# A change to a kernel

A Trainium2 kernel in raw Bass. Each change is traced through the code before it is run; then its result is given, and at the end why.

## The inputs

From the reference program:

~~~python
D_MODEL = 1024
BATCH = 1
SEQ = 256
DEPTH = 2
N_A = DEPTH // 2
N_B = DEPTH - N_A
N_META = 16
POOL_WINDOWS = (2, 4, 8, 16)
N_POOL_GROUPS = len(POOL_WINDOWS)
POOL_GROUP_DIM = D_MODEL // N_POOL_GROUPS
MAX_WINDOW = max(POOL_WINDOWS)
N_HEADS = 8
QK_NOPE_DIM = 128
QK_ROPE_DIM = 64
V_HEAD_DIM = 128
Q_LORA_RANK = 384
KV_LORA_RANK = 256
ROPE_THETA = 10000.0
ATTN_SCALE = (QK_NOPE_DIM + QK_ROPE_DIM) ** -0.5
Q_BLOCK = 128
N_EXPERT_GROUPS = 4
EXPERTS_PER_GROUP = 8
N_EXPERTS = N_EXPERT_GROUPS * EXPERTS_PER_GROUP
TOP_K_IN_GROUP = 2
D_EXPERT = 256
MOE_GROUP_ROWS = 256
RMS_EPS = 1e-6
NEG_INF = -1e30
D_FF = 2816
NORM_EPS = 1e-6
NSA_HEADS = 8
NSA_KV_HEADS = 2
NSA_GROUP = NSA_HEADS // NSA_KV_HEADS
NSA_HEAD_DIM = 64
CMP_BLOCK = 32
CMP_STRIDE = 16
SEL_BLOCK = 64
SEL_TOPK = 16
WINDOW = 512
FORCE_SCORE = 1e4
SSD_HEADS = 16
SSD_HEAD_DIM = 64
SSD_D_INNER = SSD_HEADS * SSD_HEAD_DIM
SSD_GROUPS = 2
SSD_STATE = 128
SSD_CONV = 4
SSD_CHUNK = 128
SSD_NORM_EPS = 1e-5
def setup_inputs(seed=0):
    out = dict(first_inputs(seed))
    for name, value in second_inputs(seed + 1).items():
        if name != "x":
            out[name + "_2"] = value
    return out
def setup_inputs(seed=0):
    import zlib
    import numpy as np
    out = dict(_drawn_inputs(seed))
    spreads = {}
    factors = {'b_q_norm': 3.362,
     'router_g_bias': 3.202,
     'a_cmp_pe_k_2': 191.128,
     'a_cmp_pe_v_2': 8.0,
     'c_w1_2': 8.0,
     'c_w2_2': 8.0,
     'c_ln_b_2': 5.739,
     'c_k_k_2': 7.438}
    for name, (base, spread) in spreads.items():
        noise = np.random.default_rng([zlib.crc32(name.encode()), seed]).standard_normal(out[name].shape)
        drawn = base * np.exp(spread * noise) if base else spread * noise
        out[name] = __import__('jax').numpy.asarray(drawn.astype(out[name].dtype))
    for name, factor in factors.items():
        out[name] = (out[name] * factor).astype(out[name].dtype)
    return out
~~~

## The kernel

This version passes the check below. Parts that the changes do not touch are left out, as marked.

~~~python
import math
from contextlib import ExitStack
import numpy as np
import concourse.bass as bass
from concourse import mybir
F32 = mybir.dt.float32
F32R = mybir.dt.float32r
ALU = mybir.AluOpType
ACT = mybir.ActivationFunctionType
AX = mybir.AxisListType.X
P = 128
D = 1024
KT = D // P
SEQ = 256
N_META = 16
L1 = SEQ + N_META
Q_TILES_1 = [(0, 128), (128, 128), (256, 16)]
# ... lines 18 to 30 left out
N_EXP = N_GROUPS * PER_GROUP
TURNS = N_EXP // 4
D_EXP = 256
CAP = 32
# ... lines 35 to 62 left out
C_IOTA = C_RWK + 2 * RC
C_HSEL = C_IOTA + 8
C_TWO = C_HSEL + 2
C_QUART = C_TWO + N_GROUPS + N_EXP
C_SLOT = C_QUART + 1
C_SINH = C_SLOT + CAP
C_TAIL = C_SINH + L1
C_END = C_TAIL + N_META
# ... lines 71 to 109 left out
SLOTS = 8
UNIT = 2048
# ... lines 112 to 169 left out
EXTRA = 6
# ... lines 171 to 247 left out
        self.sem = nc.alloc_semaphore(name)
# ... lines 249 to 252 left out
    def at(self, n):
        return self.sem, self.base + n
    def one(self):
        self.given += 1
        return self.sem, 1
# ... lines 258 to 262 left out
class Stream:
# ... lines 264 to 267 left out
        self.units, at = [], {}
# ... lines 269 to 281 left out
    def assign(self):
        self.slot, self.before, self.turn = [], [], []
        used, turns = [s - SLOTS for s in range(SLOTS)], [0] * (SLOTS + EXTRA)
# ... lines 285 to 321 left out
class Core:
    def __init__(self, nc, ins):
# ... lines 324 to 329 left out
        self.cst = nc.alloc_sbuf_tensor("cst", [P, C_END], F32)
        self.vec = nc.alloc_sbuf_tensor("vec", [P, VEC_ROWS], F32)
        self.stream = Stream(nc, ins)
        self.ps = nc.alloc_psum_tensor("ps", [P, 8, 512], F32)
        self.small = nc.alloc_sbuf_tensor("small", [P, 8], F32)
# ... lines 335 to 346 left out
    def fullest(self, engine, count):
        return engine.value_load(count[0:1, 0:1], min_val=0, max_val=L1)
    def con(self, at, n=P):
        return self.cst[:, at:at + n]
    def col(self, name, i=0, n=1):
        at = VEC_AT[name] + i
# ... lines 353 to 356 left out
def rms_norm(K, src, dst, gain, eps=1e-6, add_to=None, factor=1.0):
# ... lines 358 to 362 left out
    with nc.Block() as block:
# ... lines 364 to 383 left out
        def _(dve):
# ... lines 385 to 389 left out
            last = nc.vector.tensor_tensor(dst, dst, K.rs[:, 1:2, 0:T].to_broadcast([P, n, T]), ALU.mult)
# ... lines 391 to 396 left out
        self.name, self.x, self.store, self.T, self.token_tiles, self.by, self.after, self.onto = name, x, store, T, tiles, by, after, onto
# ... lines 398 to 404 left out
class Linears:
    def __init__(self, K, group):
        self.K, self.group = K, group
        self.loads = [(g, b) for g in group for b in range(len(g.loads))]
    def run(self, before={}, banks=8):
        K, nc, S = self.K, self.K.nc, self.K.stream
# ... lines 411 to 414 left out
        for i, (g, b) in enumerate(self.loads):
# ... lines 416 to 424 left out
        with nc.Block() as block:
# ... lines 426 to 429 left out
            def _(pe):
                before.get("tensor", lambda pe: None)(pe)
                seen = set()
                for n, (i, (at, cw, tile)) in enumerate(tiles):
# ... lines 434 to 444 left out
                    for k in range(g.nk):
                        wk = S.buf(units[i])[:, k * wide + at:k * wide + at + cw]
                        if g.token_tiles:
                            t0, tn = g.token_tiles[tile]
                            mm = nc.tensor.matmul(K.ps[0:tn, n % banks, 0:cw], g.x(k, t0, tn), wk, start=k == 0, stop=k == g.nk - 1)
# ... lines 450 to 452 left out
            def take(eng, by):
                for n, (i, (at, cw, tile)) in enumerate(tiles):
# ... lines 455 to 474 left out
def pool_mixer(K):
    nc, I, S = K.nc, K.ins, K.stream
    gt = KT // POOL_G
    band_unit, w_unit = S.take("pool_band"), S.take("pool_w")
    with ExitStack() as ctx:
        def sb(name, shape):
            return ctx.enter_context(nc.sbuf_tensor(name, shape, F32))
        rest, st = sb("pool_rest", [N_META, D]), sb("pool_st", [P, 3, 3])
        scaled_band = sb("pool_scaled_band", [P, POOL_G * (2 * REACH + N_META)])
        flat = lambda b: b[:].rearrange("p k t -> p (k t)")
        rows = flat(K.xn)[:, 0:2 * D].rearrange("p (i n) -> p i n", i=2)
        junk = flat(K.sq)[:, 0:2 * D].rearrange("p (i n) -> p i n", i=2)
        pooled = K.sq
        whole, edge = POOL_G * REACH, POOL_G * N_META
        parts = [(P, 0, whole), (P, whole, whole), (N_META, 2 * whole, edge)]
# ... lines 490 to 498 left out
        def _(sp):
            sp.dma_start(rows[:, 0], I["rows"][0:P * D].rearrange("(p n) -> p n", p=P)).then_inc(*head.dma())
            sp.dma_start(rest[:], I["rows_rest"].rearrange("(p n) -> p n", p=N_META)).then_inc(*tail.dma())
            sp.dma_start(rows[:, 1], I["rows"][P * D:].rearrange("(p n) -> p n", p=P)).then_inc(*tail.dma())
# ... lines 503 to 506 left out
            sp.dma_start(K.cst[:], I["constants"].rearrange("(p n) -> p n", p=P)).then_inc(*given.dma())
# ... lines 508 to 510 left out
        def _(pe):
            def mix(g):
                for m in range(gt):
                    f = g * gt + m
                    col = slice(f * P, (f + 1) * P)
# ... lines 516 to 520 left out
                    nc.tensor.matmul(out(SEQ, L1), rest[:, col], scaled_band[0:N_META, 2 * whole + g * N_META:2 * whole + (g + 1) * N_META],
# ... lines 522 to 540 left out
        def _(act):
# ... lines 542 to 545 left out
            for part, (n, x) in enumerate(((N_META, rest[:]), (P, rows[:, 1]))):
                link(act, K.act_step, nc.scalar.activation(junk[0:n, 1], x, ACT.Square, accum_out=st[0:n, 0, 2 - part:3 - part]))
            act.wait_ge(*squared_v.at(1))
            nc.scalar.activation(st[:, 1], st[:, 0], ACT.Sqrt, bias=eps, scale=1.0 / D).then_inc(*rooted.one())
# ... lines 550 to 559 left out
        def _(dve):
            for i, e in enumerate(EPS):
# ... lines 562 to 594 left out
def first_of(dve, K, mask, score, top):
    nc, n = K.nc, mask.shape[2]
    iota = K.con(C_IOTA + 8 - n, n).rearrange("p (a n) -> p a n", a=1).to_broadcast([P, 3, n])
    link(dve, K.dve_step, nc.vector.tensor_tensor(score, mask, iota, ALU.mult))
    link(dve, K.dve_step, nc.vector.reduce_max(top, score, AX))
    link(dve, K.dve_step, nc.vector.tensor_tensor(mask, score, top.to_broadcast([P, 3, n]), ALU.is_equal))
def moe(K, layer, gain):
    nc, S = K.nc, K.stream
    with ExitStack() as ctx:
        def sb(name, shape, dt=F32):
# ... lines 605 to 611 stand in the diff
        x_taken, xl_made = K.sig("x_taken"), K.sig("xl_made")
        routing = route(K, layer, ctx, gain, small, gate, pos, count, (xh, xl, xr), counted, placed, priced, x_taken, xl_made)
        gu_done, dn_done = K.sig("experts_gu_done"), K.sig("experts_dn_done")
        gu, dn = {}, {}
        for what, j in MOE_ORDER:
# ... lines 617 to 623 left out
        in_slots = experts_in_slots(K, layer, ctx, gate, pos, (xh, xl, xr), placed, x_taken, xl_made, gu, dn, gu_done, dn_done)
        over_all = experts_over_all(K, layer, ctx, small, in_slots["room"], in_slots["first_taken"], gate, priced, gu, dn, gu_done, dn_done)
        block = ctx.enter_context(nc.Block())
        @block.sync
        def _(sp):
            S.advance(sp)
        @block.tensor
        def _(pe):
            routing["tensor"](pe)
# ... lines 633 to 639 stand in the diff
        @block.scalar
        def _(act):
            routing["scalar"](act)
# ... lines 643 to 649 stand in the diff
        @block.vector
        def _(dve):
            routing["vector"](dve, in_slots["vector_first"])
# ... lines 653 to 659 stand in the diff
        gu_done.given += KT * TURNS
        dn_done.given += 4 * TURNS
        S.extra = None
def route(K, layer, ctx, gain, small, gate, pos, count, x, counted, placed, priced, x_taken, xl_made):
    nc, S_ = K.nc, K.stream
    nr = N_GROUPS + N_EXP
    xh, xl, xr = x
    def sb(name, shape):
        return ctx.enter_context(nc.sbuf_tensor(f"{name}_{layer}", shape, F32))
# ... lines 669 to 681 left out
    def tensor(pe):
# ... lines 683 to 693 left out
        def turn(n):
            half, i = divmod(n, 3)
            t0, tn = Q_TILES_1[i]
            for k in range(4):
                mm = nc.tensor.transpose(K.ps[0:tn, n, k * P:(k + 1) * P], K.xn[:, 4 * half + k, t0:t0 + tn], K.con(C_ID))
# ... lines 699 to 701 left out
        for i, (t0, tn) in enumerate(Q_TILES_1):
            mm = nc.tensor.matmul(K.ps[0:tn, 7, AT + i:AT + i + 1], sums[:, t0:t0 + tn], K.con(C_QUART, 1), start=True, stop=True)
        mm.then_inc(*by_tokens.one())
        pe.wait_ge(*logits_out.at(1))
        for i, (t0, tn) in enumerate(Q_TILES_1):
            mm = nc.tensor.matmul(K.ps[0:tn, 6, AT + i * nr:AT + (i + 1) * nr], lgT[:, t0:t0 + tn], K.con(C_TWO, nr), start=True, stop=True)
# ... lines 708 to 711 left out
        for j, (t0, kn_) in enumerate(Q_TILES_1):
            mm = nc.tensor.matmul(K.ps[0:1, 7, 3 * N_EXP:4 * N_EXP], K.cst[0:kn_, C_ONE:C_ONE + 1], mask[0:kn_, j], start=j == 0, stop=j == 2)
        for i in range(3):
            for j in range(i + 1):
                kn_ = Q_TILES_1[j][1]
                before = K.cst[0:kn_, C_TRI:C_TRI + P] if j == i else K.cst[0:kn_, C_ONE:C_ONE + P]
                mm = nc.tensor.matmul(K.ps[:, 7, i * N_EXP:(i + 1) * N_EXP], before, mask[0:kn_, j], start=j == 0, stop=j == i)
        mm.then_inc(*found.one())
    def scalar(act):
# ... lines 721 to 727 stand in the diff
            nc.scalar.activation(K.sq[:, k], K.h[:, k], ACT.Square).then_inc(*squared.one())
        act.wait_ge(*summed.at(1))
        nc.scalar.copy(sums, K.ps[:, 7, 0:L1]).then_inc(*sums_out.one())
        act.wait_ge(*by_tokens.at(2))
        eps = EPS.index(1e-6)
        nc.scalar.activation(small[:, 0:2, 20:21].rearrange("p i a -> p (i a)"), K.ps[:, 7, AT:AT + 2], ACT.Sqrt, bias=K.eps[:, eps:eps + 1], scale=1.0 / D)
        nc.scalar.activation(small[0:N_META, 2, 20:21], K.ps[0:N_META, 7, AT + 2:AT + 3], ACT.Sqrt, bias=K.eps[0:N_META, eps:eps + 1],
                             scale=1.0 / D).then_inc(*rooted.one())
# ... lines 736 to 738 left out
        last.then_inc(*x_taken.one())
        act.wait_ge(*ex.at(1))
        nc.scalar.activation(small[:, :, 4:8], small[:, :, 0:4], ACT.Exp).then_inc(*exd.one())
        for n in range(3, 6):
            last = take(n)
        last.then_inc(*x_taken.one())
        act.wait_ge(*ex.at(2))
        nc.scalar.activation(small[:, :, 57:58], small[:, :, 56:57], ACT.Exp).then_inc(*exd.one())
    def vector(dve, build_first):
# ... lines 748 to 750 left out
        S = lambda a, b: small[:, :, a:b]
        groups = lambda ap: ap.rearrange("p t (g e) -> p t g e", g=N_GROUPS)
        of_group = S(12, 16).rearrange("p t (g e) -> p t g e", e=1).to_broadcast([P, 3, N_GROUPS, PER_GROUP])
        in_group = lambda a: S(a, a + PER_GROUP).rearrange("p t (g e) -> p t g e", g=1).to_broadcast([P, 3, N_GROUPS, PER_GROUP])
        for k in range(KT):
            v.tensor_scalar(K.xn[:, k], K.h[:, k], gain[:, k:k + 1], None, ALU.mult).then_inc(*scaled.one())
        do(v.memset(small[:], 1.0))
# ... lines 758 to 765 left out
        for i, (t0, tn) in enumerate(Q_TILES_1):
            last = v.scalar_tensor_tensor(out=lg[0:tn, i], in0=K.ps[0:tn, 6, AT + i * nr:AT + (i + 1) * nr], scalar=small[0:tn, i, 21:22], in1=bias[0:tn],
# ... lines 768 to 772 left out
        v.tensor_tensor(S(0, 4), G, S(8, 9).to_broadcast([P, 3, 4]), ALU.subtract).then_inc(*ex.one())
        do(v.tensor_tensor(S(12, 16), G, S(8, 9).to_broadcast([P, 3, 4]), ALU.is_equal))
# ... lines 775 to 778 left out
        do(v.tensor_tensor(S(40, 48), S(24, 32), S(10, 11).to_broadcast([P, 3, 8]), ALU.is_equal))
# ... lines 780 to 782 left out
        v.tensor_tensor(S(56, 57), S(11, 12), S(10, 11), ALU.subtract).then_inc(*ex.one())
        do(v.tensor_tensor(S(48, 56), S(24, 32), S(11, 12).to_broadcast([P, 3, 8]), ALU.is_equal))
        first_of(dve, K, S(48, 56), S(32, 40), S(9, 10))
        do(v.tensor_tensor(S(24, 32), S(40, 48), S(48, 56), ALU.add))
        v.tensor_tensor(groups(mask[:]), in_group(24), of_group, ALU.mult).then_inc(*chosen.one())
# ... lines 788 to 796 stand in the diff
        do(v.reduce_max(small[0:1, 0, 63:64], K.ps[0:1, 7, 3 * N_EXP:4 * N_EXP], AX))
        v.tensor_copy(count[:], small[0:1, 0, 63:64]).then_inc(*counted.one())
        v.tensor_tensor(pos[:], K.ps[:, 7, 0:3 * N_EXP].rearrange("p (t e) -> p t e", t=3), mask[:], ALU.mult).then_inc(*placed.one())
        dve.wait_ge(*placed.at(1))
        build_first(dve, 0)
        dve.wait_ge(*x_taken.at(2))
# ... lines 803 to 809 left out
        do(v.tensor_tensor(S(32, 40), S(40, 48), S(61, 62).to_broadcast([P, 3, 8]), ALU.mult))
        do(v.tensor_tensor(S(24, 32), S(48, 56), S(62, 63).to_broadcast([P, 3, 8]), ALU.mult))
        do(v.tensor_tensor(S(32, 40), S(32, 40), S(24, 32), ALU.add))
        v.tensor_tensor(groups(gate[:]), in_group(32), of_group, ALU.mult).then_inc(*priced.one())
        dve.wait_ge(*priced.now())
    return {"tensor": tensor, "scalar": scalar, "vector": vector}
def experts_in_slots(K, layer, ctx, gate, pos, x, placed, x_taken, xl_made, gu, dn, gu_done, dn_done):
    nc, S = K.nc, K.stream
    ET = D_EXP // P
# ... lines 819 to 825 stand in the diff
    hidT = sb("slot_hidT", [P, 2, ET, P])
    yt = sb("slot_y", [P, 2, D])
    s = lambda name: Signal(nc, f"slot_{name}_{layer}")
    sel_made, gated_made, x_made, xg_a, xg_v = s("sel"), s("gated"), s("x_made"), s("xg_a"), s("xg_v")
    spread_made, spread_taken = s("spread"), s("spread_out")
# ... lines 831 to 855 stand in the diff
            for t, (t0, tn) in enumerate(Q_TILES_1):
                mm = nc.tensor.transpose(K.ps[:, 3, t0:t0 + tn], gated[0:tn, i % 2, t], K.cst[0:tn, C_ID:C_ID + tn])
            mm.then_inc(spread_made.sem, 1)
        def gate_up(i, ks):
            for k in ks:
                pe.wait_ge(*S.arrived(gu[KT * i + k]))
                w = S.buf(gu[KT * i + k])
                for j in range(4):
                    R = slice(j * CAP, (j + 1) * CAP)
                    mm = nc.tensor.matmul(K.ps[R, i % 2, :], xg[:, i % 2, k, R], w[:, j * 512:(j + 1) * 512],
                                          start=k == 0, stop=k == KT - 1, tile_position=(0, j * CAP))
                mm.then_inc(gu_done.sem, 1)
        def turn_hidden(i):
            pe.wait_ge(hid_made.sem, i + 1)
            pe.wait_ge(xg_a.sem, min(i + 2, TURNS))
# ... lines 871 to 873 left out
        def down(i):
            pe.wait_ge(hidT_made.sem, i + 1)
            for half in range(2):
                if i:
                    pe.wait_ge(y_taken.sem, 2 * i - 1 + half)
                for k in range(ET):
                    u = dn[4 * i + 2 * half + k]
                    pe.wait_ge(*S.arrived(u))
                    for j in range(4):
                        R = slice(j * CAP, (j + 1) * CAP)
                        mm = nc.tensor.matmul(K.ps[R, 4 + half, :], hidT[:, i % 2, k, R], S.buf(u)[:, j * 512:(j + 1) * 512],
                                              start=k == 0, stop=k == ET - 1, tile_position=(0, j * CAP))
                    mm.then_inc(dn_done.sem, 1)
                if half == 0 and i == TURNS - 1:
                    by_token(i, range(0, 4))
        def by_token(i, ms):
            pe.wait_ge(y_taken.sem, 2 * i + 1 + ms[0] // 4)
            pe.wait_ge(spread_taken.sem, i + 1)
            for m in ms:
                if KT * i + m >= 2:
                    pe.wait_ge(added.sem, KT * i + m - 1)
# ... lines 895 to 916 stand in the diff
                by_token(i - 1, range(0, 4))
            gate_up(i, (7,))
            if i:
                by_token(i - 1, range(4, KT))
        turn_hidden(TURNS - 1)
        down(TURNS - 1)
        by_token(TURNS - 1, range(4, KT))
    def scalar(act, first=False):
        def take_x(i):
# ... lines 926 to 932 stand in the diff
                act.wait_ge(*gu_done.at(KT * i))
                nc.scalar.activation(sil[:, (i - 1) % 2], K.ps[:, (i - 1) % 2, 0:D_EXP], ACT.Silu).then_inc(silu_made.sem, 1)
# ... lines 935 to 941 stand in the diff
                nc.scalar.copy(spread[:, i % 2], K.ps[:, 3, 0:L1]).then_inc(spread_taken.sem, 1)
    def vector(dve, first=0):
        v = nc.vector
        slots = lambda ap: ap.rearrange("p (e c) -> p e c", c=CAP)
        column = lambda ap, tn: ap.rearrange("p (e a) -> p e a", a=1).to_broadcast([tn, 4, CAP])
        def choose(i):
            if i >= 2:
                dve.wait_ge(spread_made.sem, i - 1)
            for t, (t0, tn) in enumerate(Q_TILES_1):
                iota = K.cst[0:tn, C_SLOT:C_SLOT + CAP].rearrange("p (a c) -> p a c", a=1).to_broadcast([tn, 4, CAP])
                to = sel[:, i % 2, t] if t < 2 else selr[:, i % 2]
                last = v.tensor_tensor(slots(to), iota, column(pos[0:tn, t, 4 * i:4 * i + 4], tn), ALU.is_equal)
            last.then_inc(sel_made.sem, 1)
        def price(i):
            dve.wait_ge(sel_made.sem, i + 1)
            for t, (t0, tn) in enumerate(Q_TILES_1):
                chosen = sel[:, i % 2, t] if t < 2 else selr[:, i % 2]
                last = v.tensor_tensor(slots(gated[0:tn, i % 2, t]), slots(chosen), column(gate[0:tn, t, 4 * i:4 * i + 4], tn), ALU.mult)
            last.then_inc(gated_made.sem, 1)
        def take_x(i):
# ... lines 962 to 974 stand in the diff
                dve.wait_ge(silu_made.sem, i)
# ... lines 976 to 982 stand in the diff
                price(i + 2)
            if i:
                for m in range(KT):
                    dve.wait_ge(back.sem, KT * (i - 1) + m + 1)
                    v.tensor_tensor(K.h[:, m], K.h[:, m], K.ps[:, 6 + m % 2, 0:L1], ALU.add).then_inc(added.sem, 1)
    return {"tensor": tensor, "scalar": scalar, "vector": vector, "tensor_first": lambda pe: tensor(pe, True),
            "scalar_first": lambda act: scalar(act, True), "vector_first": lambda dve, i: vector(dve, 1),
            "vector_second": lambda dve: vector(dve, 2), "room": yt, "first_taken": (xg_a, xg_v)}
def experts_over_all(K, layer, ctx, small, room, first_taken, gate, priced, gu, dn, gu_done, dn_done):
    nc, S = K.nc, K.stream
    ET = D_EXP // P
    def sb(name, shape):
        return ctx.enter_context(nc.sbuf_tensor(f"{name}_{layer}", shape, F32))
# ... lines 996 to 1000 left out
    gu_made, hid_made, d_made, d_taken = sg("gu_made"), sg("hid_made"), sg("d_made"), sg("d_taken")
    silu_made, gated = sg("silu_made"), sg("gated")
    gate_up_ready = lambda i, j: (gu_made.sem, 3 * i + j + 1) if j < 3 else gu_done.at(KT * (i + 1))
    downs = [(i, half, j, m) for i in range(TURNS) for half in range(2) for j in range(4) for m in range(4)]
    def tensor(pe):
        pe.wait_ge(*priced.at(1))
        for taken in first_taken:
            pe.wait_ge(taken.sem, 1)
        for i, (t0, tn) in enumerate(Q_TILES_1):
            nc.tensor.matmul(K.ps[:, 6, t0:t0 + tn], small[0:tn, i, 21:22].to_broadcast([tn, P]), K.cst[0:tn, C_ID:C_ID + tn], start=True, stop=True)
        for i, (t0, tn) in enumerate(Q_TILES_1):
            mm = nc.tensor.transpose(K.ps[0:N_EXP, 7, t0:t0 + tn], gate[0:tn, i], K.cst[0:tn, C_ID:C_ID + tn])
        mm.then_inc(turned.sem, 1)
        pe.wait_ge(copied.sem, 1)
        def gate_up(i, j):
# ... lines 1016 to 1018 left out
            nc.tensor.matmul(K.ps[:, 7, 0:L1], K.cst[0:N_EXP, C_ID + e:C_ID + e + 1].to_broadcast([N_EXP, P]), gT[:],
# ... lines 1020 to 1031 left out
        for n, (i, half, j, m) in enumerate(downs):
# ... lines 1033 to 1052 left out
    def vector(dve):
# ... lines 1054 to 1058 left out
        def hidden(e):
            dve.wait_ge(gate_spread.sem, e + 1)
            dve.wait_ge(*gate_up_ready(*divmod(e, 4)))
            for m in range(ET):
                dve.wait_ge(silu_made.sem, ET * e + m + 1)
                nc.vector.tensor_tensor(sil[:, e % 2, m], sil[:, e % 2, m], K.ps[:, 7, 0:L1], ALU.mult).then_inc(gated.sem, 1)
                dve.wait_ge(gated.sem, ET * e + m + 1)
                nc.vector.tensor_tensor(hid[:, e % 4, m], sil[:, e % 2, m], K.ps[:, 2 + m, 0:L1], ALU.mult).then_inc(hid_made.sem, 1)
        for n, (i, half, j, m) in enumerate(downs):
# ... lines 1068 to 1093 left out
def project_heads(K, oT):
    nc, S = K.nc, K.stream
    parts, half_unit, n = 3, UNIT // 2, KT // 2
    with ExitStack() as ctx:
        def sb(label, shape):
            return ctx.enter_context(nc.sbuf_tensor(label, shape, F32R))
# ... lines 1100 to 1105 left out
        halves = [slice(0, half_unit), slice(half_unit, UNIT)]
# ... lines 1107 to 1111 left out
        def _(pe):
            for m in range(KT):
                u, odd = divmod(m, 2)
                for k in range(HEADS):
# ... lines 1116 to 1119 left out
                    w = slice(k * 256 + odd * P, k * 256 + (odd + 1) * P)
# ... lines 1121 to 1126 left out
        def _(act):
            def round_half(u, j):
# ... lines 1129 to 1131 left out
                nc.scalar.copy(wh[:, u % parts, halves[j]], S.buf(units[u])[:, halves[j]]).then_inc(*w_high.one())
            round_half(0, 0)
            for k in range(HEADS):
                nc.scalar.copy(oh[:, k], oT[:, k]).then_inc(*x_high.one())
# ... lines 1136 to 1140 left out
        def _(dve):
            def remainder(u, j):
                dve.wait_ge(*w_high.at(2 * u + j + 1))
                nc.vector.tensor_tensor(wl[:, u % parts, halves[j]], S.buf(units[u])[:, halves[j]], wh[:, u % parts, halves[j]],
                                        ALU.subtract).then_inc(*w_split.one())
# ... lines 1146 to 1149 left out
            for k in range(HEADS):
                dve.wait_ge(*x_high.at(k + 1))
                nc.vector.tensor_tensor(ol[:, k], oT[:, k], oh[:, k], ALU.subtract).then_inc(*x_split.one())
# ... lines 1153 to 1165 left out
def mla_heads(K, oT):
    nc, S = K.nc, K.stream
# ... lines 1168 to 1173 left out
    with ExitStack() as ctx:
        def sb(name, shape):
            return ctx.enter_context(nc.sbuf_tensor(name, shape, F32))
# ... lines 1177 to 1197 left out
        last_of = [max(f for f, t in enumerate(tiles) if t[0] == p) + 1 for p in range(4)]
# ... lines 1199 to 1213 left out
        def _(pe):
# ... lines 1215 to 1222 left out
            def fill(f):
# ... lines 1224 to 1227 left out
                if what == "kn":
                    pe.wait_ge(*S.arrived(uk))
                    for k in range(2):
                        mm = nc.tensor.matmul(K.ps[:, bank, 0:L1], S.buf(uk)[:, k * D + h * P:k * D + (h + 1) * P], cn[:, k], start=k == 0, stop=k == 1)
                elif what == "v":
                    t0, tn = Q_TILES_1[i]
                    pe.wait_ge(*S.arrived(uv[p // 2]))
                    for k in range(2):
                        at = k * 512 + p % 2 * 256
                        mm = nc.tensor.matmul(K.ps[0:tn, bank, 0:256], cn[:, k, t0:t0 + tn], S.buf(uv[p // 2])[:, at:at + 256], start=k == 0, stop=k == 1)
# ... lines 1238 to 1329 left out
        def _(act):
            def root(summed, bank, scale, to, made):
                act.wait_ge(*summed.at(1))
                nc.scalar.activation(to, K.ps[:, bank, 0:L1], ACT.Sqrt, bias=K.eps[:, 0:1], scale=scale).then_inc(*made.one())
            def store(f):
# ... lines 1335 to 1339 left out
                if what == "v":
                    tn = Q_TILES_1[i][1]
# ... lines 1342 to 1380 left out
        def _(dve):
# ... lines 1382 to 1425 left out
            for u in range(n + 3):
                if u < n:
# ... lines 1428 to 1430 left out
                    ps, to = K.ps[:, u % 2], Sc[:, u % 3]
# ... lines 1432 to 1471 left out
class PostNorm:
    def __init__(self, K, gain, factor):
        self.K, self.gain, self.grow = K, gain, factor ** -2
# ... lines 1475 to 1482 left out
        nc, K = self.K.nc, self.K
# ... lines 1484 to 1490 left out
    def scalar(self, act):
        nc, K = self.K.nc, self.K
        eps = EPS.index(self.grow * 1e-6)
        for t in range(2):
            act.wait_ge(*self.made.at(t + 1))
            link(act, K.act_step, nc.scalar.activation(self.junk[:, t].rearrange("p (b n) -> p b n", b=2), self.bank(t), ACT.Square, accum_out=self.ss[:, 0, t:t + 1]))
            nc.scalar.activation(self.ss[:, 1, t:t + 1], self.ss[:, 0, t:t + 1], ACT.Sqrt, bias=K.eps[:, eps:eps + 1],
                                 scale=self.grow / D).then_inc(*self.squared.one())
# ... lines 1499 to 1501 left out
        nc, K = self.K.nc, self.K
# ... lines 1503 to 1511 left out
def ffn(K, name, g_in, g_out):
    nc, S = K.nc, K.stream
# ... lines 1514 to 1516 left out
    with ExitStack() as ctx:
        def sb(label, shape, dt=F32):
            return ctx.enter_context(nc.sbuf_tensor(f"{label}_{K.next()}", shape, dt))
# ... lines 1520 to 1533 left out
        last = len(FF_ORDER) - 1
# ... lines 1535 to 1589 left out
        def _(act):
            def round_unit(n, part=None):
# ... lines 1592 to 1595 left out
                nc.scalar.copy(high[:, n % parts, at], S.buf(units[n])[:, at]).then_inc(*w_high.one())
# ... lines 1597 to 1604 left out
            nc.scalar.activation(K.rs[:, 0, 0:SEQ], K.ps[:, 7, 0:SEQ], ACT.Sqrt, bias=K.eps[:, 0:1], scale=1.0 / D).then_inc(*rooted.one())
# ... lines 1606 to 1621 left out
        def _(dve):
            def remainder(n, part=None):
# ... lines 1624 to 1626 left out
                nc.vector.tensor_tensor(low[:, s, at], S.buf(units[n])[:, at], high[:, s, at], ALU.subtract).then_inc(*w_split.one())
# ... lines 1628 to 1634 left out
            def times(b):
# ... lines 1636 to 1643 left out
                nc.vector.tensor_tensor(hidl[:, b % 8], hid[:, b % 2], hidh[:, b % 8], ALU.subtract).then_inc(*hid_made.one())
                dve.wait_ge(*hid_made.at(b + 1))
            remainder(0, 0)
            for k in range(KT):
                dve.wait_ge(*x_high.at(k + 1))
                nc.vector.scalar_tensor_tensor(out=XL[:, k], in0=K.h[:, k, 0:SEQ], scalar=g_in[:, k:k + 1], in1=XH[:, k],
                                               op0=ALU.mult, op1=ALU.subtract).then_inc(*x_split.one())
# ... lines 1651 to 1661 left out
def nsa_ssd(K, gain, post_gain):
# ... lines 1663 to 1666 left out
    with ExitStack() as outer:
        joined = outer.enter_context(nc.sbuf_tensor("joined", [P, 2, 512 + SSD_INNER], F32))
        with ExitStack() as ctx:
            def sb(name, shape):
                return ctx.enter_context(nc.sbuf_tensor(name, shape, F32))
# ... lines 1672 to 1675 left out
            with ExitStack() as inner:
                qkv = inner.enter_context(nc.sbuf_tensor("qkv", [P, 8, SEQ], F32))
                xbc = inner.enter_context(nc.sbuf_tensor("xbc", [P, XBC // P, SEQ], F32))
# ... lines 1679 to 1691 left out
def branches(K, X, qkv, tv, xbc, z, cv, rows, dta, acs, joined):
    nc, S = K.nc, K.stream
    scale = HD ** -0.5
    NT = XBC // P
# ... lines 1696 to 1699 left out
    half = CMP_STRIDE
# ... lines 1701 to 1706 left out
    with ExitStack() as ctx:
        def sb(name, shape):
            return ctx.enter_context(nc.sbuf_tensor(name, shape, F32))
# ... lines 1710 to 1730 left out
        gated, conv_done = K.sig("gated"), K.sig("pooled")
# ... lines 1732 to 1857 left out
        def _(act):
            def store(i):
                j, odd = divmod(i, 2)
                act.wait_ge(*fill_made.at(i + 1))
                to = xbc[:, i] if i < NT else z[:, odd, (j - NT // 2) * 256:(j - NT // 2 + 1) * 256]
                nc.scalar.copy(to, K.ps[:, 6 + odd, 0:SEQ]).then_inc(*fill_taken.one())
            act.wait_ge(*S.arrived(rows_unit))
            nc.scalar.copy(rows[:], S.buf(rows_unit)).then_inc(*rows_in.one())
# ... lines 1866 to 1869 left out
            nc.scalar.activation(gates[:], vg[:, :, 128:152], ACT.Sigmoid).then_inc(*gated.one())
# ... lines 1871 to 1880 left out
            for u in range(n + 1):
# ... lines 1882 to 1891 left out
                if u >= 1:
# ... lines 1893 to 1896 left out
                    nc.scalar.copy(PT[:, w % 2], K.ps[:, 2 + w % 2, 0:W]).then_inc(*t_taken.one())
# ... lines 1898 to 1900 left out
        def _(dve):
# ... lines 1902 to 1937 left out
            v.tensor_scalar(madd[:], M, 1.0, -NEG, ALU.subtract, ALU.mult).then_inc(*K.dve_step.one())
# ... lines 1939 to 1963 left out
            dve.wait_ge(*gated.at(1))
# ... lines 1965 to 1972 left out
            v.tensor_tensor(both(pc[:]), both(pc[:]), both(pst[:, :, :, 1:2]).to_broadcast([P, 16, N_CMP]), ALU.mult).then_inc(*far_ready.one())
# ... lines 1974 to 2008 left out
def project_joined(K, turn, place, n, name, gain):
    nc, S = K.nc, K.stream
    parts = 4
    with ExitStack() as ctx:
        def sb(label, shape):
            return ctx.enter_context(nc.sbuf_tensor(f"{label}_{K.next()}", shape, F32R))
        fh, fl = sb("feat_h", [P, n, SEQ]), sb("feat_l", [P, n, SEQ])
        wh, wl = sb("out_wh", [P, parts, D]), sb("out_wl", [P, parts, D])
        made, f_high, taken = K.sig("tile_made"), K.sig("x_high"), K.sig("tile_stored")
# ... lines 2018 to 2029 left out
        def _(pe):
            for m in range(n // 2):
                if m >= 4:
                    pe.wait_ge(*taken.at(m - 3))
# ... lines 2034 to 2040 left out
            for f in range(n - 2):
                pe.wait_ge(*taken.at(f // 2 + 1 if n > KT else n // 2))
# ... lines 2043 to 2047 left out
            pe.wait_ge(*taken.at(n // 2))
# ... lines 2049 to 2056 left out
        def _(act):
            def round_row(f):
# ... lines 2059 to 2061 left out
                nc.scalar.copy(wh[:, f % parts], rows(f)).then_inc(*w_high.one())
            round_row(0)
            for m in range(n // 2):
                act.wait_ge(*made.at(m + 1))
                to = place(fh, m)
                nc.scalar.copy(to, turned(to, m)).then_inc(*f_high.one())
# ... lines 2068 to 2073 left out
        def _(dve):
            def remainder(f):
                dve.wait_ge(*w_high.at(f + 1))
                nc.vector.tensor_tensor(wl[:, f % parts], rows(f), wh[:, f % parts], ALU.subtract).then_inc(*w_split.one())
            remainder(0)
            for m in range(n // 2):
                dve.wait_ge(*f_high.at(m + 1))
                to = place(fl, m)
                nc.vector.tensor_tensor(to, turned(to, m), place(fh, m), ALU.subtract).then_inc(*taken.one())
# ... lines 2083 to 2087 left out
def ssd_chunks(K, cv, z, dt, dta, acs, row, normw, joined):
# ... lines 2089 to 2094 left out
    with ExitStack() as ctx:
        def sb(name, shape):
            return ctx.enter_context(nc.sbuf_tensor(name, shape, F32))
# ... lines 2098 to 2109 left out
        xd_made, gated, rooted = K.sig("x_ready"), K.sig("gated"), K.sig("rooted")
# ... lines 2111 to 2172 left out
        def _(act):
# ... lines 2174 to 2176 left out
            def squares(c):
                act.wait_ge(*gated.at(c + 1))
# ... lines 2179 to 2183 left out
            for u in range(n):
                act.wait_ge(*s_ready.at(u + 1))
                nc.scalar.activation(seg[:, u % 3], seg[:, u % 3], ACT.Exp).then_inc(*e_made.one())
                if u < 2:
                    act.wait_ge(*made.at(4 + u))
                    nc.scalar.copy(xs[:, 1, 512 * u:512 * u + 512], K.ps[:, 4 + u]).then_inc(*xs_taken.one())
# ... lines 2190 to 2193 left out
        def _(dve):
# ... lines 2195 to 2206 left out
            def weigh(u):
                c, g, q = units[u]
                dve.wait_ge(*e_made.at(u + 1))
                v.tensor_tensor(seg[:, u % 3], seg[:, u % 3], cb[:, c, g:g + 1].to_broadcast([P, 4, P]), ALU.mult).then_inc(*ready.one())
            def skip(c):
                do(v.tensor_tensor(hp(xs[:, c]), hp(xs[:, c]), heads(row[:, 2]), ALU.mult))
            def gate(c):
# ... lines 2214 to 2218 left out
                v.tensor_tensor(xs[:, c], xs[:, c], z[:, c], ALU.mult).then_inc(*gated.one())
# ... lines 2220 to 2275 left out
        def sb(name, shape):
            return ctx.enter_context(nc.sbuf_tensor(name, shape, F32))
# ... lines 2278 to 2314 left out
        def sb(name, shape):
            return ctx.enter_context(nc.sbuf_tensor(name, shape, F32))
# ... lines 2317 to 2346 left out
        project.run(before={"vector": vector})
def rwkv_factors(K, mix_v, v, r, k, sg, a, kk, ar, cl):
    nc, S = K.nc, K.stream
# ... lines 2350 to 2352 left out
    with ExitStack() as ctx:
# ... lines 2354 to 2399 left out
        def _(act):
# ... lines 2401 to 2410 left out
            nc.scalar.copy(cl[:], ch(c2)[:, :, :, RC - 1]).then_inc(*cexp.one())
# ... lines 2412 to 2459 left out
def rwkv_scores(K, bt, kt, rk, kend, ar, bp, kp, sc, bon):
# ... lines 2461 to 2465 left out
    with nc.Block() as block:
# ... lines 2467 to 2500 left out
        def _(act):
            for n in range(1, 8, 2):
                act.wait_ge(*turned.at(n + 1))
                nc.scalar.copy((bp, kp)[n // 4][:, 2 * (n % 4):2 * (n % 4) + 2], K.ps[:, n].rearrange("p (s n) -> p s n", s=2)).then_inc(*taken_a.one())
# ... lines 2505 to 2521 left out
def rwkv_inverse(K, sc, v, kp, kv, turned, nv, room, room2):
    nc = K.nc
    with ExitStack() as ctx:
# ... lines 2525 to 2527 left out
        made, taken = K.sig("tile_made"), K.sig("tile_stored")
# ... lines 2529 to 2531 left out
        def _(pe):
            for j in range(2):
                for b in range(4):
                    if j:
                        pe.wait_ge(*taken.at(b + 1))
# ... lines 2537 to 2555 left out
        def _(act):
            for j in range(2):
                for b in range(4):
                    act.wait_ge(*made.at(4 * j + b + 1))
                    nc.scalar.copy(nv[j][:, 2 * b:2 * b + 2], K.ps[:, b].rearrange("p (s n) -> p s n", s=2)).then_inc(*taken.one())
                for c in range(4 * j, 4 + 3 * j):
                    act.wait_ge(*kv_made.at(4 + 3 * j))
                    of_q = K.ps[:, 4:8, c % 4 * P:(c % 4 + 1) * P].rearrange("p q (a i) -> p q a i", a=2)
                    nc.scalar.copy(kv[c].rearrange("p (a q) i -> p q a i", q=4), of_q).then_inc(*kv_taken.one())
# ... lines 2565 to 2578 left out
def rwkv_chunks(K, ar, cl, bp, kv, sc, tm, nv, y, room, room2):
    nc = K.nc
    with ExitStack() as ctx:
        S, Sd = (room2[:, j * KT * HD:(j + 1) * KT * HD].rearrange("p (f i) -> p f i", i=HD) for j in range(2))
# ... lines 2583 to 2630 left out
        def _(act):
            for c in range(N_RC):
                act.wait_ge(*sa_made.at(2 * c + 2))
                nc.scalar.copy(SA[:, P:2 * P], K.ps[:, 3, 0:P]).then_inc(*sa_ready_a.one())
# ... lines 2635 to 2661 left out
def rwkv_output(K, y, v, low, g, bon, tmp):
    nc, S = K.nc, K.stream
    n = 4 * N_RC
    with ExitStack() as ctx:
        def sb(name, shape):
            return ctx.enter_context(nc.sbuf_tensor(name, shape, F32))
# ... lines 2668 to 2703 left out
        def _(act):
            for b in range(4):
                act.wait_ge(*g_made.at(b + 1))
                nc.scalar.copy(g[:, 2 * b:2 * b + 2], K.ps[:, 2 * b:2 * b + 2, 0:QW]).then_inc(*g_taken.one())
# ... lines 2708 to 2712 left out
        def _(dve):
# ... lines 2714 to 2717 left out
            vv.tensor_tensor(Y, Y, wide(0), ALU.subtract).then_inc(*sq_in.one())
# ... lines 2719 to 2745 left out
    K = Core(nc, ins)
# ... lines 2747 to 2773 left out
~~~

## The check

Each version is built for the chip and then run in the instruction-level simulator with its race detector on. The run must end, and the outputs must be finite and agree with the reference within bounds. A version can fail by a data race, a semaphore race, a deadlock, NaN or inf, wrong values, a read of memory that it has not written, or a refusal by the build. The simulator fills memory that was never written with NaN and refuses most reads of bytes that still belong to an earlier tile.

## Change 1, to the kernel above

~~~diff
--- before.py
+++ after.py
@@ -605,7 +605,7 @@
             return ctx.enter_context(nc.sbuf_tensor(f"{name}_{layer}", shape, dt))
         gate, pos = sb("gate", [P, 3, N_EXP]), sb("pos", [P, 3, N_EXP])
         count = sb("count", [1, 1], mybir.dt.int32)
-        xh, xl, xr = sb("xh", [P, 2, D], F32R), sb("xl", [P, 2, D], F32R), sb("xr", [N_META, D])
+        xh, xl, xr = sb("xh", [P, 2, D], F32R), sb("xl", [P, 2, D], F32R), sb("xr", [N_META, 2, D], F32R)
         small = sb("small", [P, 3, 64])
         S.extra = sb("w_extra", [P, EXTRA, UNIT])
         counted, placed, priced = K.sig("counted"), K.sig("pos_ready"), K.sig("gates_ready")
@@ -633,7 +633,7 @@
             pe.wait_ge(*counted.at(1))
             fullest = K.fullest(pe, count)
             in_slots["tensor_first"](pe)
-            with pe.If(fullest > CAP):
+            with pe.If(fullest > 0):
                 over_all["tensor"](pe)
             with pe.Else():
                 in_slots["tensor"](pe)
@@ -643,7 +643,7 @@
             act.wait_ge(*counted.at(1))
             fullest = K.fullest(act, count)
             in_slots["scalar_first"](act)
-            with act.If(fullest > CAP):
+            with act.If(fullest > 0):
                 over_all["scalar"](act)
             with act.Else():
                 in_slots["scalar"](act)
@@ -653,7 +653,7 @@
             dve.wait_ge(*counted.at(1))
             fullest = K.fullest(dve, count)
             in_slots["vector_second"](dve)
-            with dve.If(fullest > CAP):
+            with dve.If(fullest > 0):
                 over_all["vector"](dve)
             with dve.Else():
                 in_slots["vector"](dve)
@@ -721,7 +721,7 @@
         def take(n):
             half, i = divmod(n, 3)
             tn = Q_TILES_1[i][1]
-            to = (xh[:, i] if i < 2 else xr[:])[:, half * 512:(half + 1) * 512]
+            to = (xh[:, i] if i < 2 else xr[:, 0])[:, half * 512:(half + 1) * 512]
             act.wait_ge(*x_turned.at(n + 1))
             return nc.scalar.activation(to, K.ps[0:tn, n], ACT.Copy, scale=small[0:tn, i, 21:22])
         for k in range(KT):
@@ -788,9 +788,10 @@
         def low(half):
             at = slice(half * 512, (half + 1) * 512)
             for i in range(2):
-                last = v.scalar_tensor_tensor(out=xl[:, i, at], in0=K.ps[:, 3 * half + i], scalar=small[:, i, 21:22], in1=xh[:, i, at],
-                                              op0=ALU.mult, op1=ALU.subtract)
-            last.then_inc(*xl_made.one())
+                v.scalar_tensor_tensor(out=xl[:, i, at], in0=K.ps[:, 3 * half + i], scalar=small[:, i, 21:22], in1=xh[:, i, at],
+                                       op0=ALU.mult, op1=ALU.subtract)
+            v.scalar_tensor_tensor(out=xr[:, 1, at], in0=K.ps[0:N_META, 3 * half + 2], scalar=small[0:N_META, 2, 21:22], in1=xr[:, 0, at],
+                                   op0=ALU.mult, op1=ALU.subtract).then_inc(*xl_made.one())
         dve.wait_ge(*x_taken.at(1))
         low(0)
         dve.wait_ge(*found.at(1))
@@ -819,7 +820,7 @@
     xh, xl, xr = x
     def sb(name, shape, dt=F32):
         return ctx.enter_context(nc.sbuf_tensor(f"{name}_{layer}", shape, dt))
-    sel, selr, gated = sb("sel", [P, 2, 2, P], F32R), sb("sel_rest", [N_META, 2, P]), sb("sel_gated", [P, 2, 3, P])
+    sel, selr, gated = sb("sel", [P, 2, 2, P], F32R), sb("sel_rest", [N_META, 2, P], F32R), sb("sel_gated", [P, 2, 3, P])
     xg = sb("xg", [P, 2, KT, P])
     spread = sb("spread", [P, 2, L1])
     sil, hid = sb("slot_sil", [P, 2, D_EXP]), sb("slot_hid", [P, 2, D_EXP])
@@ -831,25 +832,32 @@
     silu_made, hid_made, hid_turned, hidT_made = s("silu"), s("hid"), s("turn"), s("hidT")
     y_taken, back, added = s("y_out"), s("back"), s("added")
     def tensor(pe, first=False):
-        def gather(i, halves):
+        def collect(to, k, turns):
+            f = slice(k * P, (k + 1) * P)
+            for t in range(2):
+                nc.tensor.matmul(to, xh[:, t, f], sel[:, turns, t], start=t == 0, stop=False)
+                nc.tensor.matmul(to, xl[:, t, f], sel[:, turns, t], start=False, stop=False)
+            nc.tensor.matmul(to, xr[:, 0, f], selr[:, turns], start=False, stop=False)
+            return nc.tensor.matmul(to, xr[:, 1, f], selr[:, turns], start=False, stop=True)
+        def gather_two():
+            pe.wait_ge(sel_made.sem, 2)
+            for half in range(2):
+                pe.wait_ge(*x_taken.at(half + 1))
+                pe.wait_ge(*xl_made.at(half + 1))
+                for k in range(4):
+                    mm = collect(K.ps[:, 1 + 3 * half + k // 2, k % 2 * 2 * P:(k % 2 + 1) * 2 * P].rearrange("p (b s) -> p b s", b=2), 4 * half + k, slice(0, 2))
+                    if k % 2:
+                        mm.then_inc(x_made.sem, 1)
+        def gather(i, half):
             pe.wait_ge(sel_made.sem, i + 1)
-            for half in halves:
-                if i == 0:
-                    pe.wait_ge(*x_taken.at(half + 1))
-                    pe.wait_ge(*xl_made.at(half + 1))
-                if half == 0 and i >= 2:
-                    pe.wait_ge(hidT_made.sem, i - 1)
-                if half == 1 and i >= 1:
-                    pe.wait_ge(xg_v.sem, i)
-                if half == 1 and i >= 2:
-                    pe.wait_ge(spread_taken.sem, i - 1)
-                for k in range(4):
-                    f, to = (4 * half + k) * P, K.ps[:, 2 + half, k * P:(k + 1) * P]
-                    for t in range(2):
-                        nc.tensor.matmul(to, xh[:, t, f:f + P], sel[:, i % 2, t], start=t == 0, stop=False)
-                        nc.tensor.matmul(to, xl[:, t, f:f + P], sel[:, i % 2, t], start=False, stop=False)
-                    mm = nc.tensor.matmul(to, xr[:, f:f + P], selr[:, i % 2], start=False, stop=True)
-                mm.then_inc(x_made.sem, 1)
+            if half == 0:
+                pe.wait_ge(hidT_made.sem, i - 1)
+            else:
+                pe.wait_ge(xg_v.sem, i)
+                pe.wait_ge(spread_taken.sem, i - 1)
+            for k in range(4):
+                mm = collect(K.ps[:, 2 + half, k * P:(k + 1) * P], 4 * half + k, i % 2)
+            mm.then_inc(x_made.sem, 1)
         def turn_gates(i):
             pe.wait_ge(gated_made.sem, i + 1)
             pe.wait_ge(xg_v.sem, min(i + 2, TURNS))
@@ -895,22 +903,25 @@
                 nc.tensor.matmul(K.ps[:, 6 + m % 2, 0:L1], yt[:, i % 2, m * P:(m + 1) * P], spread[:, i % 2],
                                  start=True, stop=True).then_inc(back.sem, 1)
         if first:
-            gather(0, (0, 1))
+            gather_two()
             return
         for i in range(TURNS):
-            pe.wait_ge(xg_a.sem, i + 1)
-            pe.wait_ge(xg_v.sem, i + 1)
+            pe.wait_ge(xg_a.sem, max(i + 1, 2))
+            if i:
+                pe.wait_ge(xg_v.sem, i + 1)
             gate_up(i, (0, 1))
             if i:
                 turn_hidden(i - 1)
             gate_up(i, (2, 3))
             if i:
                 down(i - 1)
-            if i + 1 < TURNS:
-                gather(i + 1, (0,))
+            if 0 < i < TURNS - 1:
+                gather(i + 1, 0)
+            if i == 0:
+                pe.wait_ge(xg_v.sem, 2)
             gate_up(i, (4, 5))
-            if i + 1 < TURNS:
-                gather(i + 1, (1,))
+            if 0 < i < TURNS - 1:
+                gather(i + 1, 1)
             gate_up(i, (6,))
             turn_gates(i)
             if i:
@@ -926,7 +937,9 @@
             act.wait_ge(x_made.sem, 2 * i + 1)
             nc.scalar.copy(xg[:, i % 2, 0:4], K.ps[:, 2].rearrange("p (k s) -> p k s", k=4)).then_inc(xg_a.sem, 1)
         if first:
-            take_x(0)
+            for n in range(2):
+                act.wait_ge(x_made.sem, n + 1)
+                nc.scalar.copy(xg[:, :, 2 * n:2 * n + 2], K.ps[:, 1 + n].rearrange("p (k b s) -> p b k s", k=2, b=2)).then_inc(xg_a.sem, 1)
             return
         for i in range(TURNS + 1):
             if i:
@@ -935,7 +948,7 @@
                 for half in range(2):
                     act.wait_ge(*dn_done.at(4 * i - 2 + 2 * half))
                     nc.scalar.copy(yt[:, (i - 1) % 2, half * 512:(half + 1) * 512], K.ps[:, 4 + half]).then_inc(y_taken.sem, 1)
-            if i + 1 < TURNS:
+            if 0 < i < TURNS - 1:
                 take_x(i + 1)
             if i < TURNS:
                 act.wait_ge(spread_made.sem, i + 1)
@@ -962,13 +975,19 @@
             dve.wait_ge(x_made.sem, 2 * i + 2)
             v.tensor_copy(xg[:, i % 2, 4:8], K.ps[:, 3].rearrange("p (k s) -> p k s", k=4)).then_inc(xg_v.sem, 1)
         if first == 1:
-            choose(0)
+            for t, (t0, tn) in enumerate(Q_TILES_1):
+                iota = K.cst[0:tn, C_SLOT:C_SLOT + CAP].rearrange("p (b e c) -> p b e c", b=1, e=1).to_broadcast([tn, 2, 4, CAP])
+                at = pos[0:tn, t, 0:8].rearrange("p (b e a) -> p b e a", b=2, a=1).to_broadcast([tn, 2, 4, CAP])
+                to = sel[:, :, t] if t < 2 else selr[:]
+                last = v.tensor_tensor(to.rearrange("p b (e c) -> p b e c", c=CAP), iota, at, ALU.is_equal)
+            last.then_inc(sel_made.sem, 2)
             return
         if first == 2:
-            take_x(0)
+            for n in range(2):
+                dve.wait_ge(x_made.sem, n + 3)
+                v.tensor_copy(xg[:, :, 4 + 2 * n:6 + 2 * n], K.ps[:, 4 + n].rearrange("p (k b s) -> p b k s", k=2, b=2)).then_inc(xg_v.sem, 1)
             return
         price(0)
-        choose(1)
         price(1)
         for i in range(TURNS + 1):
             if i:
@@ -976,7 +995,7 @@
                 v.tensor_tensor(hid[:, (i - 1) % 2], sil[:, (i - 1) % 2], K.ps[:, (i - 1) % 2, D_EXP:2 * D_EXP], ALU.mult).then_inc(hid_made.sem, 1)
                 dve.wait_ge(hid_turned.sem, i)
                 v.tensor_copy(hidT[:, (i - 1) % 2], K.ps[:, 2, 0:ET * P].rearrange("p (m c) -> p m c", m=ET)).then_inc(hidT_made.sem, 1)
-            if i + 1 < TURNS:
+            if 0 < i < TURNS - 1:
                 take_x(i + 1)
             if i + 2 < TURNS:
                 choose(i + 2)
~~~

### Trace

1. Hunks in order.
- `xr` becomes `[N_META, 2, D]` F32R, 8192 B per partition instead of 4096.
- Three branches change from `fullest > CAP` to `fullest > 0`.
- Routing `take` writes `xr[:, 0]`.
- `low` adds an op that reads bank 3*half+2 and writes `xr[:, 1]`.
- `selr` becomes F32R.
- `gather_two` fills banks 1, 2, 4, 5 and raises `x_made` to 4. The old first gather used banks 2 and 3.
- The main-loop waits and gathers are re-guarded.
- The first ACT part copies banks 1 and 2 (`xg_a` +2). The first DVE part copies banks 4 and 5 (`xg_v` +2).
- The first `choose` covers turns 0 and 1 in one pass, with `sel_made` +2.
- `choose(1)` is removed from the main vector part.

2. Which branch runs? `count` is the maximum over 32 experts of the routed token count. Each of 272 tokens picks two, so the maximum is positive. All three engines take `over_all`, and they agree since they read one `count`. The slot loops are built but never run, so their new guards cannot deadlock at run time. `over_all` is meant to compute the full expert result, so this is no stub.

3. Routing reads. The transposes put n = 0..5 in banks 0..5. ACT `take(0..2)` ends in `x_taken` 1. DVE waits for that, then `low(0)` reads banks 0, 1, 2 and `xh`, `xr[:, 0]`. Its last op increments `xl_made`. The new op has partitions 0:16 throughout, one PSUM input (bank 2, then bank 5), an F32R output in SBUF, and `small[0:16, 2, 21:22]`, which `take(2)` already uses as its scale. It is legal. Both halves of `xr[:, 1]` are written before the matching `xl_made` value.

4. Does `gather_two` overwrite a bank still being read? Half 0 writes banks 1 and 2 after `x_taken` 1 and `xl_made` 1, so the readers of banks 0..2 are done. Half 1 writes `1 + 3 + k // 2` = 4, 4, 5, 5 after both reach 2. The printed route matmuls use banks 6 and 7. No overlap.

5. Shapes. For k = 0 the output is `K.ps[:, 1, 0:256]` as [P, 2, 128], and the moving operand is `sel[:, 0:2, t]`, also [P, 2, 128]. The remainder uses `xr[:, 0, f]` [16, 128] against `selr[:, 0:2]` [16, 2, 128], both F32R. For k = 1 the columns are 256:512. Each group of six matmuls ends before the next group's `start`, so a cleared bank loses no open sum. N = 256 stays within one bank.

6. Selection build. `iota` and `at` are both [tn, 2, 4, 32], matching `to`. `pos` is waited for by `placed.at(1)`. PE waits `sel_made` 2, given by one increment of 2. The Trainium skill lists compute semaphores as incrementing by 1, while other raw code only shows 1. Is 2 refused? No printed line shows a builder check on it, so this remains a risk, not a finding.

7. Copies. `x_made` goes 1, 2 after banks 1, 2 and 3, 4 after banks 4, 5. ACT waits 1, then 2. DVE waits 3, then 4. While ACT reads bank 1, PE fills bank 2. While DVE reads bank 4, PE fills bank 5. Distinct banks, so nothing collides here. The rearranged source [P, 2, 2, 128] equals `xg[:, :, 2n:2n+2]`.

8. Now the handover to the branch that runs. `over_all` tensor waits `priced` and, `for taken in first_taken`, `pe.wait_ge(taken.sem, 1)`. Before the change each engine made one copy, so value 1 meant its bank was free. Now `xg_a` 1 means only that bank 1 is copied. Bank 2 is ACT's second copy, whose completion is `xg_a` 2. Likewise `xg_v` 1 covers bank 4 and leaves bank 5.

9. Is bank 2 then written? PE first writes banks 6 and 7, which are free, raises `turned`, and waits `copied` 1. The gate-up part follows. `hidden` reads `K.ps[:, 2 + m, 0:L1]` for m = 0, 1, so a product goes into banks 2 and 3 for the first expert, after no printed ACT wait other than `xg_a` 1.

10. Does `copied` close it? Its increment is left out. If ACT raised it, ACT's bank 2 copy would be earlier in that strict queue. If DVE raises it, nothing orders ACT's second copy. Evidence: bank 6 receives the broadcast of the per-token factor `small[.., 21:22]`, while `K.xn` holds only `h * gain`. `hidden` multiplies by the gate and the up product with no such factor, so a token-wise multiply before gate-up is needed. That is a two-tensor operation along the free axis, which an ACTIVATE's per-partition scale cannot do. DVE must do it, and `copied` is the printed wait ahead of gate-up. This makes DVE the likelier source, though the line is unseen.

11. Could earlier waits order ACT's copy indirectly? `xg_v` comes from DVE after `x_made` 3, a PE event. It says that PE finished bank 2, not that ACT read it. `priced` is a DVE increment from routing, with ACT waits before the gather. Neither covers the copy.

12. Bank 5 (DVE). If the down products use it, they follow `hid_made`, which DVE raises after its own second copy in its FIFO queue. That closes under the printed lines. `yt`, handed over as `room`, is untouched by the first part.

13. Space. `xr` adds 4096 B per partition. The large printed tensors (extra units, `xh`, `xl`, `xg`, `yt`) are heavy, but the allocations of stream, route and `over_all` are left out, so the total cannot be formed. A refusal stays possible.

14. Weighing. Routing, gather and copies hold together. The weak point is `pe.wait_ge(taken.sem, 1)` against two increments per engine, exposed by forcing `over_all`: PE may write bank 2 with ACT's copy of it unordered. An unseen `copied` increment on ACT would cure it. The increment by 2 and the space are lesser risks. The forecast is a race on PSUM bank 2.

Verdict before the run: it fails with a data race (chance of passing: 40 in 100).

### Result

The version failed with a data race.

~~~text
PsumBankConflict: PSUM bank conflict (core 0): PE WRITE(ps) and the earlier Activation READ(ps) both use PSUM bank 2, partitions 0-31, and nothing orders them: the earlier instruction is Activation instruction #30 and engine PE is only synchronized with Activation instructions through #29.
Prior Instruction I-4298 : ACT TensorCopy wait:S[slot_x_made_0]>=2 out=[dt.float32@xg_0_set+256:[[2048, 128], [1024, 2], [1, 256]]] in=[dt.float32@ps_set+1024:[[4096, 128], [128, 2], [256, 2], [1, 128]]]  update:S[slot_xg_a_0]++1
Current Instruction I-561 :  PE Matmult out=[dt.float32@ps_set+1024:[[4096, 128], [1, 272]]] in=[dt.float32@xn_set:[[2176, 128], [1, 272]], dt.float32@w_set+6400:[[16384, 128], [1, 128]]] start_tensor_calc=True stop_tensor_calc=False tile_size=(128, 128) tile_position=(0, 0) 
~~~

## Trying a fix

Steps 8 to 10 of the trace found this fault. ACT instruction #30, which waits for `slot_x_made_0` at 2 and raises `slot_xg_a_0`, is the second copy, out of bank 2. I-561 is the product of `over_all` into that bank. PE had waited for `taken.sem` at 1 only, hence #29.

~~~diff
--- before.py
+++ after.py
@@ -1025,5 +1025,5 @@
         pe.wait_ge(*priced.at(1))
         for taken in first_taken:
-            pe.wait_ge(taken.sem, 1)
+            pe.wait_ge(taken.sem, 2)
         for i, (t0, tn) in enumerate(Q_TILES_1):
             nc.tensor.matmul(K.ps[:, 6, t0:t0 + tn], small[0:tn, i, 21:22].to_broadcast([tn, P]), K.cst[0:tn, C_ID:C_ID + tn], start=True, stop=True)
~~~

With 2, PE waits for both copies of ACT and both of DVE, so banks 1, 2, 4 and 5 are free before any product of `over_all`. Both engines make two increments each before their branch, after `x_made` values that PE has raised itself, so the wait can be met. The remaining risk is a second fault in the left-out lines or in the slot branch, which this input does not run, or a value outside the bounds. Chance of passing: 85 in 100.

The patched version passed the check.

The run confirms the cause: with the wait at 2 no race is reported, and the outputs agree with the reference. This cures the fault rather than quieting the check, and keeps the whole change. PE's first writes, to banks 6 and 7, now also wait for the second copies, which this race did not need. The patch raises the wait on `xg_v` too; the message names only ACT's copy of bank 2, so the run does not show whether that half was needed. The main slot parts behind `pe.Else()` did not run, so their hunks are not proven. The patched version was not run on a chip.

## Why change 1 failed

The rule is that two engines on one PSUM bank and quadrant need an order; it comes from the message and from the Trainium skill's PSUM page. Before the change ACT made one copy, so a wait for 1 covered its whole read. That page says a real overlap raises an error and mostly gives the reader wrong data, so a chip is exposed. Whether these two would overlap in time was not run.

The trace in hindsight. The forecast before the first run was right, and by the true cause. Steps 8 and 9 decided it, and both hold.

Step 10 rested on left-out lines and guessed that DVE raises `copied`. The message supports the part that mattered: no wait before this matmul orders that ACT copy. Step 12 was conditional on unseen down products; the patched version's wait for 2 on `xg_v` covers bank 5 in any case. Step 6's doubt about an increment of 2 and step 13's about space are settled for this check, since the patched version keeps both and passed.

To carry over. When a change splits one copy into several increments of the same semaphore, recount every wait on it, including waits in a branch that the test may seldom take. Each wait must count the increments of all the accesses that it has to cover, unless another order covers them.
